# A change to a kernel

A Trainium2 kernel in raw Bass. Each change is traced through the code before it is run; then its result is given, and at the end why.

## The inputs

From the reference program:

~~~python
D_MODEL = 1024
BATCH = 1
SEQ = 256
DEPTH = 1
MEM_LEN = 256
HEAD_DIM = 64
N_HEADS = D_MODEL // HEAD_DIM
N_KV_GROUPS = 4
HEADS_PER_GROUP = N_HEADS // N_KV_GROUPS
CMP_BLOCK = 32
CMP_STRIDE = 16
SEL_BLOCK = 64
SEL_TOP_N = 16
WINDOW = 512
Q_BLOCK = 128
SEL_Q_CHUNK = 16
CONV_CH = D_MODEL
CONV_WIDTH = 31
X_HEADS = 4
X_HEAD_DIM = D_MODEL // X_HEADS
D_FF = int(math.ceil(8 * D_MODEL / 3 / 256)) * 256
REL_BUCKETS = 32
REL_MAX_DIST = 128
EPS = 1e-6
SPLIT_SIZES = (
    2 * CONV_CH,
    N_HEADS * HEAD_DIM,
    N_KV_GROUPS * HEAD_DIM,
    N_KV_GROUPS * HEAD_DIM,
    N_KV_GROUPS * HEAD_DIM,
    N_KV_GROUPS * HEAD_DIM,
    N_KV_GROUPS * HEAD_DIM,
    N_KV_GROUPS * HEAD_DIM,
    3 * N_HEADS,
    D_MODEL,
    D_MODEL,
)
N_IN = sum(SPLIT_SIZES)
SPLIT_POINTS = tuple(int(v) for v in np.cumsum(SPLIT_SIZES)[:-1])
D_MIX = D_MODEL
D_A = D_MIX // 2
D_B = D_MIX - D_A
A_GROUPS = 8
A_GROUP_DIM = D_A // A_GROUPS
CHUNK = 128
B_HEADS = 8
N_KEYS = 128
def setup_inputs(seed=0):
    out = dict(first_inputs(seed))
    for name, value in second_inputs(seed + 1).items():
        if name != "x":
            out[name + "_2"] = value
    return out
def setup_inputs(seed=0):
    import zlib
    import numpy as np
    out = dict(_drawn_inputs(seed))
    spreads = {}
    factors = {'norm_mix_g': 3.104,
     'conv_ln_g': 2.726,
     'norm_x_g': 6.649,
     'ln_v_g_2': 10.55,
     'ln_v_b_2': 9.861,
     'b_spatial_2': 10.412,
     'out_norm_a_g_2': 10.774,
     'out_norm_b_g_2': 10.305,
     'norm2_g_2': 9.936,
     'final_norm_g_2': 8.178,
     'conv_dw_b': 3.234,
     'conv_ln_b': 4.726,
     'norm_ffn_g': 4.305}
    for name, (base, spread) in spreads.items():
        noise = np.random.default_rng([zlib.crc32(name.encode()), seed]).standard_normal(out[name].shape)
        drawn = base * np.exp(spread * noise) if base else spread * noise
        out[name] = __import__('jax').numpy.asarray(drawn.astype(out[name].dtype))
    for name, factor in factors.items():
        out[name] = (out[name] * factor).astype(out[name].dtype)
    return out
~~~

## The kernel

This version passes the check below. Parts that the changes do not touch are left out, as marked.

~~~python
from contextlib import ExitStack
import math
import numpy as np
import concourse.bass as bass
from concourse import mybir
F32 = mybir.dt.float32
F32R = mybir.dt.float32r
U32 = mybir.dt.uint32
ALU = mybir.AluOpType
ACT = mybir.ActivationFunctionType
AX = mybir.AxisListType.X
P = 128
S = 256
TT = S // P
SHIFTS = 16
D = 1024
KC = D // P
RING = 4
# ... lines 19 to 21 left out
G, R, HD = 4, 4, 64
# ... lines 23 to 25 left out
NCMP = (S - CMP_BLOCK) // CMP_STRIDE + 1
XH, XHD = 4, 256
# ... lines 28 to 42 left out
(G_MIX, G_X, G_FFN, G_FINAL, G_NORM1, G_NORM2, CONV_B, CONV_LNG, CONV_LNB, G_OUT2, G_BOTH) = range(11)
def build(nc, stream, xT_d, memT_d, cols_d, dw_d, onehot_d, relb_d, pos_d, w1_d, w2_d, ident_d, iota_d,
          lnv_d, rope_d, wsT_d, bs_d, lc_d, skT_d, fg_d, out_d):
    ctx = ExitStack()
    with ctx:
        def sb(name, shape, dt=F32):
            return ctx.enter_context(nc.sbuf_tensor(name, shape, dt))
        def sem(name):
            return ctx.enter_context(nc.semaphore(name))
        raw = sb("ring_raw", [P, RING, D])
        w_hi = sb("ring_hi", [P, RING, D], F32R)
        w_lo = sb("ring_lo", [P, RING, D], F32R)
        a_hi = sb("operand_hi", [P, KC, S], F32R)
        a_lo = sb("operand_lo", [P, KC, S], F32R)
        h_hi = sb("hidden_hi", [P, 2, S], F32R)
        h_lo = sb("hidden_lo", [P, 2, S], F32R)
        arena = sb("arena", [P, P * S])
        ident = sb("ident", [P, P])
        ones = sb("ones_mean", [P, P])
        cols = sb("gain_columns", [P, 11, KC])
# ... lines 63 to 67 left out
        mx = sb("row_max", [P, 2, 6])
        sums = sb("row_sum", [P, 2, 6])
        rinv = sb("row_scale", [P, 2, 6])
# ... lines 71 to 80 left out
        xT = at(0, KC, S)
# ... lines 82 to 84 left out
        qT = at(8192, KC, S)
# ... lines 86 to 93 left out
        vx = at(25600, TT, D)
# ... lines 95 to 110 left out
        xprob = at(29936, 2, 512)
        xpT = at(4096, 2, 512)
# ... lines 113 to 149 left out
        bank = [ctx.enter_context(nc.psum_tensor(f"bank{b}", [P, 512], F32)) for b in range(8)]
# ... lines 151 to 154 left out
        unit_done = sem("unit_done")
        bank_free = [sem(f"bank_free{b}") for b in range(8)]
# ... lines 157 to 169 left out
        opnd_hi = sem("opnd_hi")
        opnd_ready = sem("opnd_ready")
# ... lines 172 to 191 left out
        conv_act = sem("conv_act")
        y_ready = sem("y_ready")
        xs = sem("xs")
        xs_max = sem("xs_max")
        xs_rinv = sem("xs_rinv")
# ... lines 197 to 202 stand in the diff
        stat_std = sem("stat_std")
        ln2 = sem("ln2")
        mixed = sem("mixed")
        roped = sem("roped")
        qk_t = sem("qk_t")
# ... lines 208 to 224 left out
        fin_copy = sem("fin_copy")
        fin_out = sem("fin_out")
        fg_in = sem("fg_in")
        stored = sem("stored")
        U = FIRST
        (O_MEM, O_MIX, O_CONV, O_Y, O_X, O_XO, O_FFN, O_2, O_MIX2, O_PEER, O_EXP) = range(11)
        FIRST_USE = [U[n] for n in ("xk", "kc", "pw", "wout", "xq", "xo", "ffn", "ua", "wout2", "wq2", "expert_u")]
        FROM_PSUM = (O_XO, O_MIX2)
        READY = [KC * (k + 1 - sum(f < k for f in FROM_PSUM)) for k in range(11)]
        (N_MIX, N_X, N_FFN, N_2, N_PEER) = range(5)
        SQUARED = [1 + KC * (k - 1) for k in range(6)]
        uses, filled, base = [0] * 8, {}, {}
        def emptied(eng, name):
            b, n = filled[name]
            eng.wait_ge(bank_free[b], n)
        block = ctx.enter_context(nc.Block())
        @block.sync
        def _(sp):
# ... lines 243 to 260 left out
        def _(pe):
            def take(b, name=None):
                if uses[b]:
                    pe.wait_ge(bank_free[b], uses[b])
                uses[b] += 1
                if name is not None:
                    filled[name] = (b, uses[b])
            def drained(*banks):
                for b in banks:
                    pe.wait_ge(bank_free[b], uses[b])
            def unit(u):
                pe.wait_ge(lo_ready, u + 1)
            def three(out, wh, wl, xh, xl, start, stop, **kw):
                pe.matmul(out, wh, xh, start=start, stop=False, **kw)
                pe.matmul(out, wh, xl, start=False, stop=False, **kw)
                return pe.matmul(out, wl, xh, start=False, stop=stop, **kw)
            def chunk_ready(k, c):
                pe.wait_ge(opnd_ready, READY[k] - KC + c + 1)
            def project_cols(u, b, name=None, first=None):
                s = u % RING
                unit(u)
                take(b, name)
                for c in range(KC):
                    c0 = slice(c * P, (c + 1) * P)
                    if first is not None:
                        chunk_ready(first, c)
                    m = three(bank[b][:, 0:S], w_hi[:, s, c0], w_lo[:, s, c0], a_hi[:, c, :], a_lo[:, c, :],
                              c == 0, c == KC - 1)
                m.then_inc(unit_done, 1)
            def project_rows(u0, b, name, first=None):
                for t in range(TT):
                    take(b + t, (name, t))
                for j in range(4):
# ... lines 294 to 306 left out
                    m.then_inc(unit_done, 1)
            def operand(k):
                if k in FROM_PSUM:
                    drained(4, 5, 6, 7)
                else:
                    pe.wait_ge(opnd_ready, READY[k])
            def norm(k, b=3):
                take(b, ("norm", k))
                for c in range(KC):
                    pe.wait_ge(norm_sq, SQUARED[k] + c + 1 if k else 1)
                    m = pe.matmul(bank[b][:, 0:S], ones[:], sq[:, c, :], start=c == 0, stop=c == KC - 1)
                m.then_inc(norm_sum, 1)
# ... lines 319 to 326 left out
            cj = 0
# ... lines 328 to 350 left out
            drained(0)
            take(2, "kcmp")
            pe.matmul(bank[2][:, 0:G * NCMP], w2[0:HD, 0, :], cmid[0:HD, 0, :], start=True, stop=True).then_inc(cmp_o, 1)
            drained(1)
# ... lines 355 to 359 left out
            drained(*range(8))
# ... lines 361 to 385 left out
            def nsa_values(hh):
# ... lines 387 to 397 left out
                pe.matmul(o[r, 0:S], vcmp[0:NCMP, gp, r], pcT[0:NCMP, s, :], start=False, stop=True,
                          skip_group_check=True).then_inc(attended, 1)
# ... lines 400 to 411 left out
            m.then_inc(unit_done, 1)
# ... lines 413 to 415 left out
            drained(4, 5)
            for hh in range(NH):
# ... lines 418 to 422 left out
                project_cols(U["gattn"] + hh, 5, ("gate", hh))
            pe.wait_ge(taps, KC * CONV_W)
            take(0, "cmean")
# ... lines 426 to 429 left out
            take(1, "cvar")
            for c in range(KC):
                m = pe.matmul(bank[1][:, 0:S], ones[:], hf[:, c, :], start=c == 0, stop=c == KC - 1)
            m.then_inc(conv_var, 1)
            for k, name in ((O_CONV, "pw"), (O_Y, "wout")):
                operand(k)
                for n in range(8):
# ... lines 437 to 480 stand in the diff
                    pe.wait_ge(bank_free[b], free)
                for c in range(KC):
                    c0 = slice(c * P, (c + 1) * P)
                    if first is not None:
                        chunk_ready(first, c)
                    m = three(bank[b][:, 0:S], w_hi[:, slot, c0], w_lo[:, slot, c0], a_hi[:, c, :], a_lo[:, c, :],
                              c == 0, c == KC - 1)
                m.then_inc(unit_done, 1)
            def ffn_down(u, slot, f, par, first=False, last=False):
                pe.wait_ge(lo_ready, u + 1)
                pe.wait_ge(hid_ready, f + 1)
                for c in range(KC):
                    c0 = slice(c * P, (c + 1) * P)
                    m = three(bank[c // 2][:, (c % 2) * S:(c % 2 + 1) * S], w_hi[:, slot, c0], w_lo[:, slot, c0],
                              h_hi[:, par, :], h_lo[:, par, :], first and c % 2 == 0, last, skip_group_check=True)
                m.then_inc(unit_done, 1)
# ... lines 497 to 500 left out
                        had = uses[b + n] + (1 if (k + 1) % 2 == 0 else 0) + k // 2
                        ffn_up(i * 12 + (u0 + 2 + 3 * k + n), (u0 + 2 + 3 * k + n) % RING, b + n, i * 2 + had)
                    ffn_down(i * 12 + (u0 + 4 + 3 * k), (u0 + 4 + 3 * k) % RING, i * 4 + k, k % 2, first and k == 0)
            u0 = U["ffn"]
# ... lines 505 to 510 stand in the diff
            with pe.Fori(1, 5) as i:
                ffn_four(i)
            f = FC - 1
            u = u0 + 2 + 3 * (f - 1)
# ... lines 515 to 521 left out
            for n, name in enumerate(("ua", "va", "q2", "k2", "v2")):
                project_rows(U[name], 2 * (n % 2), name, O_2 if n == 0 else None)
                if n == 0:
                    norm(N_2, 7)
            pe.wait_ge(ln2, TT)
            pe.wait_ge(const2_in, 96)
            for t in range(TT):
                take(4 + t, ("mixed", t))
# ... lines 530 to 543 left out
            drained(0, 1, 6, 7)
# ... lines 545 to 552 left out
            for h in range(H2):
# ... lines 554 to 563 left out
                drained(2 + s)
# ... lines 565 to 606 left out
            def expert_up(u, slot, b, free, first=None):
                pe.wait_ge(lo_ready, u + 1)
                pe.wait_ge(bank_free[b], free)
                for c in range(KC):
                    c0 = slice(c * P, (c + 1) * P)
# ... lines 612 to 615 left out
                m.then_inc(unit_done, 1)
# ... lines 617 to 747 left out
        def _(act):
# ... lines 749 to 754 left out
            def hi_to(n):
                for u in range(rounded[0], min(n, UNITS)):
                    hi(u, u % RING)
                rounded[0] = max(rounded[0], n)
            def after(ins):
                ins.then_inc(act_seq, 1)
                seq[0] += 1
                act.wait_ge(act_seq, seq[0])
# ... lines 763 to 765 left out
            def copy_cols(name, n, dst, scale=1.0, func=ACT.Copy):
                from_unit(U[name] + n)
                b, _ = filled[(name, n)]
                act.activation(dst, bank[b][:, 0:S], func, scale=scale).then_inc(bank_free[b], 1)
            def copy_rows(name, first, dst, scale=1.0, func=ACT.Copy):
                from_unit(first + 3)
                for t in range(TT):
                    b, _ = filled[(name, t)]
                    act.activation(dst[t], bank[b][:, :], func, scale=scale).then_inc(bank_free[b], 1)
            def norm(k, b=3):
                act.wait_ge(norm_sum, k + 1)
                act.activation(std[:], bank[b][:, 0:S], ACT.Sqrt, bias=eps[:, 0:1]).then_inc(bank_free[b], 1)
            def squares(c):
                act.activation(sq[:, c, :], xT[:, c, :], ACT.Square).then_inc(norm_sq, 1)
            def residual_squares(name):
                for j in range(KC):
                    hi_to(U[name] + j + RING)
                    emptied(act, (name, j))
                    squares(j)
            def scaled_operand(k, gain):
                operand(k, lambda c: xT[:, c, :], lambda c: None, scale=lambda c: cols[:, gain, c:c + 1])
            def operand(k, source, ready, first=0, scale=None):
                hi_to(FIRST_USE[k] + RING - 1)
                act.wait_ge(unit_done, FIRST_USE[k]) if FIRST_USE[k] else None
                for c in range(KC):
                    ready(c)
                    act.activation(a_hi[:, c, :], source(c), ACT.Copy, scale=1.0 if scale is None else scale(c))\
                       .then_inc(opnd_hi, 1)
            def normed_operand(k, n):
                operand(k, lambda c: hf[:, c, :], lambda c: act.wait_ge(norm_out, KC * n + c + 1))
# ... lines 796 to 798 left out
            operand(O_MEM, lambda c: hf[:, c, :], lambda c: act.wait_ge(mem_in, 16))
            act.wait_ge(x_in, 16)
            act.activation(sq, xT, ACT.Square).then_inc(norm_sq, 1)
# ... lines 802 to 804 left out
            act.activation(brow[0:NH, 0:S], bank[2][0:NH, 0:S], ACT.Copy).then_inc(bank_free[2], 1)
# ... lines 806 to 814 left out
            for j in range(KC):
# ... lines 816 to 818 left out
                b, _ = filled[("uconv", 2 * j + 1)]
# ... lines 820 to 831 left out
            for odd in range(2):
                r = slice(odd * HD, (odd + 1) * HD)
                k4 = bank[2][r, 0:G * NCMP].rearrange("p (a o n) -> p a o n", a=2, o=2)[:, :, odd, :]
                ins = act.activation(kcmp[r, :].rearrange("p (a n) -> p a n", a=2), k4, ACT.Copy)
            ins.then_inc(bank_free[2], 1)
# ... lines 837 to 839 left out
            def nsa_exp(hh):
                s = hh % 2
                act.wait_ge(biased, hh + 1)
                for b in range(3):
                    for t in range(TT):
# ... lines 845 to 847 left out
                        ins = act.activation(v, v, ACT.Exp, bias=mx[:, s, k:k + 1], accum_out=sums[:, s, k:k + 1])
                ins.then_inc(exped, 1)
            from_unit(U["gates"])
            for t in range(TT):
                b, _ = filled[("gates", t)]
# ... lines 853 to 858 left out
            def gate_copy(n):
                act.wait_ge(unit_done, U["gattn"] + n + 1)
                dst = gatt[:, n, :] if n < KC else gcon[:, n - KC, :]
                act.activation(dst, bank[5][:, 0:S], ACT.Copy).then_inc(bank_free[5], 1)
            for hh in range(NH):
# ... lines 864 to 867 left out
                act.activation(pT[:, s, 0, :], bank[2][:, 0:384], ACT.Copy).then_inc(bank_free[2], 1)
                act.activation(pT[:, s, 1, :], bank[3][:, 0:384], ACT.Copy).then_inc(bank_free[3], 1)
                act.activation(pcT[0:NCMP, s, :], bank[6 + s][0:NCMP, 0:S], ACT.Copy).then_inc(bank_free[6 + s], 1)
# ... lines 871 to 876 left out
            emptied(act, ("gate", NH - 1))
# ... lines 878 to 881 left out
            for c in range(KC):
                act.wait_ge(conv_ln, c + 1)
                act.activation(sq[:, c, :], hf[:, c, :], ACT.Silu, bias=cols[:, CONV_LNB, c:c + 1]).then_inc(conv_act, 1)
            operand(O_CONV, lambda c: sq[:, c, :], lambda c: act.wait_ge(conv_act, c + 1))
            hi_to(U["wout"] + RING - 1)
            operand(O_Y, lambda c: hf[:, c, :], lambda c: act.wait_ge(y_ready, c + 1))
            residual_squares("wout")
            scaled_operand(O_X, G_X)
            norm(N_X)
            def x_exp(h):
                s = h % 2
                act.wait_ge(xs_max, h + 1)
# ... lines 894 to 921 stand in the diff
                act.activation(act2[:, par, :], act2[:, par, :], ACT.Silu).then_inc(silu_done, 1)
            def ffn_hi(par, f):
                act.wait_ge(ffn_prod, f + 1)
# ... lines 925 to 930 stand in the diff
            with act.Fori(0, 5) as i:
                for k in range(4):
                    u, par = u0 + 2 + 3 * k, (k + 1) % 2
                    hi(i * 12 + (u + 3), (u + 3) % RING)
# ... lines 935 to 941 left out
            hi_to(u + RING)
            ffn_silu(1, n0[2] + 1 + f // 2)
            hi_to(u + 1 + RING)
            ffn_hi(1, f)
            hi_to(U["ua"] + RING - 1)
            for b in range(4):
                emptied(act, ("ffn", b))
                for c in (2 * b, 2 * b + 1):
                    squares(c)
# ... lines 951 to 958 left out
            def copy_scaled(name, dst, col, func=ACT.Copy):
                from_unit(U[name] + 3)
                for t in range(TT):
                    b, _ = filled[(name, t)]
                    act.activation(dst[:, t, :], bank[b][:, :], func, scale=col[:, t:t + 1]).then_inc(bank_free[b], 1)
# ... lines 964 to 969 left out
            for n in range(2):
                for half in range(2):
                    act.wait_ge(qk_t, 2 * n + half + 1)
                    act.activation(qk2T[:, n, 2 * half:2 * half + 2, :].rearrange("p a b -> p (a b)"), bank[6 + half][:, :],
                                   ACT.Copy).then_inc(bank_free[6 + half], 1)
            def exp2(h):
                s = h % 2
                act.wait_ge(s2_biased, h + 1)
                for t in range(TT):
                    v = prob2[:, s, t * S:(t + 1) * S]
                    ins = act.activation(v, v, ACT.Exp, bias=mx[:, s, t:t + 1], accum_out=sums[:, s, t:t + 1])
                ins.then_inc(s2_exp, 1)
            exp2(0)
            for h in range(H2):
# ... lines 984 to 989 left out
                act.activation(pT2[:, s, :], bank[2 + s][:, :], ACT.Copy).then_inc(bank_free[2 + s], 1)
            row_std(stat[:, 4:8], TT + 1)
            for c in range(KC):
                act.wait_ge(mix_t, c + 1)
                b, _ = filled[("mixT", c)]
                act.activation(a_hi[:, c, :], bank[b][:, 0:S], ACT.Copy, scale=cols[:, G_OUT2, c:c + 1]).then_inc(opnd_hi, 1)
# ... lines 996 to 1001 left out
            def subkey_copy(hp):
                act.wait_ge(sk_s, hp + 1)
                b, _ = filled[("sk", hp)]
# ... lines 1005 to 1013 left out
            def early_gelu(i, k):
                u = u0 + k
                hi(i * RING + (u + 3), (u + 3) % RING)
                act.wait_ge(unit_done, i * RING + (u + 1))
# ... lines 1018 to 1023 left out
            for t in range(TT):
                act.activation(pick[:, 2, t, :], pick[:, 2, t, :], ACT.Exp, scale=rcol[:, t:t + 1]).then_inc(c_exp, 1)
# ... lines 1026 to 1034 left out
            def late_gelu(i, k):
                u = u0 + k
                hi(i * RING + (u + 3), (u + 3) % RING)
                act.wait_ge(unit_done, i * RING + (u + 1))
# ... lines 1039 to 1076 left out
        def _(dve):
            split_done, seq = [0], [0]
            def lo(u, slot):
                dve.wait_ge(hi_ready, u + 1)
                dve.tensor_tensor(w_lo[:, slot, :], raw[:, slot, :], w_hi[:, slot, :].bitcast(F32), ALU.subtract)\
                   .then_inc(lo_ready, 1)
            def lo_to(n):
                for u in range(split_done[0], min(n, UNITS)):
                    lo(u, u % RING)
                split_done[0] = max(split_done[0], n)
            def after(ins):
                ins.then_inc(dve_seq, 1)
                seq[0] += 1
                dve.wait_ge(dve_seq, seq[0])
# ... lines 1091 to 1093 left out
            def rstd(b_name):
                emptied(dve, b_name)
                after(dve.reciprocal(std[:], std[:]))
# ... lines 1097 to 1101 left out
            def scaled_rest(k, gain):
                lo_to(FIRST_USE[k] + RING - 1)
                for c in range(KC):
                    dve.wait_ge(opnd_hi, KC * k + c + 1)
                    dve.scalar_tensor_tensor(a_lo[:, c, :], xT[:, c, :], cols[:, gain, c:c + 1], a_hi[:, c, :].bitcast(F32),
                                             ALU.mult, ALU.subtract).then_inc(opnd_ready, 1)
# ... lines 1108 to 1114 left out
            def residual(name):
                for j in range(KC):
                    from_unit(U[name] + j)
                    b, _ = filled[(name, j)]
                    dve.tensor_tensor(xT[:, j, :], bank[b][:, 0:S], xT[:, j, :], ALU.add).then_inc(bank_free[b], 1)
                for j in range(KC):
                    emptied(dve, (name, j))
# ... lines 1122 to 1133 left out
            def glu(j):
                dve.wait_ge(unit_done, U["uconv"] + 2 * j + 2)
                emptied(dve, ("uconv", 2 * j + 1))
                b, _ = filled[("uconv", 2 * j)]
# ... lines 1138 to 1140 left out
            def tap(n):
# ... lines 1142 to 1144 left out
                if k == 0:
                    ins = dve.tensor_scalar(cacc[:, c, :], v, w, cols[:, CONV_B, c:c + 1], ALU.mult, ALU.add)
                else:
                    dve.wait_ge(taps, n - 1)
                    ins = dve.scalar_tensor_tensor(cacc[:, c, :], v, w, cacc[:, c, :], ALU.mult, ALU.add)
                ins.then_inc(taps, 1)
# ... lines 1151 to 1162 left out
            def nsa_bias(hh):
# ... lines 1164 to 1167 left out
                for b in range(2):
                    for t in range(TT):
                        n0, n1 = ((0, P), (P, 384))[t]
                        ins = dve.tensor_tensor_reduce(prob[:, s, 384 * b + n0:384 * b + n1], bank[b][:, n0:n1],
                                                       bias[:, hh, P:S] if t == 0 else bias[:, hh, 0:S], 1.0, MAX_FLOOR,
                                                       ALU.add, ALU.max, mx[:, s, 2 * b + t:2 * b + t + 1])
                    ins.then_inc(bank_free[b], 1)
                for t in range(TT):
                    j0 = CMP_BLOCK - 1 + P * (1 - t)
                    ins = dve.tensor_tensor_reduce(prob[:, s, 768 + t * NCMP:768 + (t + 1) * NCMP],
# ... lines 1178 to 1183 left out
                dve.tensor_scalar(mx[:, s, :], mx[:, s, :], -1.0, None, ALU.mult).then_inc(biased, 1)
            def nsa_scale(hh):
# ... lines 1186 to 1190 left out
                dve.tensor_tensor(r3, r3, gates[:, :, hh, :], ALU.mult).then_inc(scale_ready, 1)
            def nsa_out(c):
                dve.wait_ge(attended, 2 * c + 2)
                b, _ = filled[("o", c)]
                dve.tensor_copy(qT[:, c, :], bank[b][:, 0:S]).then_inc(bank_free[b], 1)
# ... lines 1196 to 1227 left out
            emptied(dve, "cmean")
            dve.tensor_tensor(hf, cacc, cacc, ALU.mult).then_inc(conv_cent, 1)
            dve.wait_ge(conv_var, 1)
            rstd("cvar")
            for c in range(KC):
                dve.scalar_tensor_tensor(hf[:, c, :], cacc[:, c, :], cols[:, CONV_LNG, c:c + 1], std[:], ALU.mult, ALU.mult)\
                   .then_inc(conv_ln, 1)
            dve.wait_ge(gate_sig, 2)
            dve.tensor_tensor(qT, qT, gatt, ALU.mult)
            operand_rest(O_CONV, lambda c: sq[:, c, :])
            for j in range(KC):
                from_unit(U["pw"] + j) if j < KC - 1 else (lo_to(U["wout"] + RING - 1), dve.wait_ge(unit_done, U["wout"]))
                b, _ = filled[("pw", j)]
                dve.tensor_tensor(cacc[:, j, :], bank[b][:, 0:S], gcon[:, j, :], ALU.mult).then_inc(bank_free[b], 1)
                emptied(dve, ("pw", j))
                if j == 0:
                    dve.wait_ge(conv_act, KC)
                dve.tensor_tensor(hf[:, j, :], cacc[:, j, :], qT[:, j, :], ALU.add).then_inc(y_ready, 1)
            operand_rest(O_Y, lambda c: hf[:, c, :])
# ... lines 1247 to 1253 stand in the diff
                   .then_inc(bank_free[b], 1)
# ... lines 1255 to 1281 stand in the diff
                dve.tensor_tensor(act2[:, par, :], bank[4 + 2 * par][:, 0:S], std[:], ALU.mult)\
                   .then_inc(bank_free[4 + 2 * par], 1)
            def ffn_gate(u, par, f, n):
                dve.wait_ge(unit_done, u + 2)
                dve.tensor_tensor(gate[:, par, :], bank[5 + 2 * par][:, 0:S], std[:], ALU.mult)\
                   .then_inc(bank_free[5 + 2 * par], 1)
                dve.wait_ge(silu_done, f + 1)
                dve.wait_ge(bank_free[5 + 2 * par], n)
                dve.tensor_tensor(act2[:, par, :], gate[:, par, :], act2[:, par, :], ALU.mult).then_inc(ffn_prod, 1)
            def hidden_rest(par, hi_sem, ready, n):
# ... lines 1292 to 1299 stand in the diff
            with dve.Fori(0, 5) as i:
                for k in range(4):
                    u, par = u0 + 2 + 3 * k, (k + 1) % 2
                    lo(i * 12 + (u + 3), (u + 3) % RING)
                    ffn_pre(i * 12 + u, par)
                    lo(i * 12 + (u + 4), (u + 4) % RING)
                    ffn_gate(i * 12 + u, par, i * 4 + (k + 1), i * 2 + (n0[1 + 2 * par] + 1 + (k + 1) // 2))
                    hidden_rest(par, hid_hi, hid_ready, i * 4 + (k + 2))
                    lo(i * 12 + (u + 5), (u + 5) % RING)
# ... lines 1309 to 1311 left out
            lo_to(u + RING)
            ffn_pre(u, 1)
            ffn_gate(u, 1, f, n0[3] + 1 + f // 2)
            lo_to(u + 1 + RING)
            hidden_rest(1, hid_hi, hid_ready, FC)
            lo_to(U["ua"] + RING - 1)
            dve.wait_ge(unit_done, U["ua"])
            for b in range(4):
                v = xT[:, 2 * b:2 * b + 2, :].rearrange("p a b -> p (a b)")
                dve.tensor_tensor(v, v, bank[b][:, :], ALU.add).then_inc(bank_free[b], 1)
# ... lines 1322 to 1327 left out
            b, _ = filled[("cols", N_2)]
            dve.tensor_tensor(pcol, bank[6][:, 1:2 * TT:2], pcol, ALU.add).then_inc(bank_free[b], 1)
# ... lines 1330 to 1332 left out
            dve.reciprocal(pcol, pcol).then_inc(col_std, 1)
            dve.wait_ge(col_std, 3)
            dve.tensor_scalar(pcolq, pcol, HD2 ** -0.5, None, ALU.mult).then_inc(col_std, 1)
            lo_to(U["ua"] + RING)
            rstd(("norm", N_2))
            for c in range(KC):
                dve.wait_ge(opnd_ready, READY[O_2] - KC + c + 1)
                dve.scalar_tensor_tensor(xT[:, c, :], xT[:, c, :], cols[:, G_FINAL, c:c + 1], std[:], ALU.mult, ALU.mult)
            lo_to(U["va"] + RING)
            dve.wait_ge(unit_done, U["va"] + 1)
# ... lines 1343 to 1353 left out
            for t in range(TT):
# ... lines 1355 to 1357 left out
                dve.tensor_tensor(va[:, t, :], va[:, t, :], lnv[:, 1, :], ALU.add).then_inc(ln2, 1)
                lo_to(U["q2"] + RING + 1 + t)
            for n, (name, rows) in enumerate((("q2", q2), ("k2", k2))):
                for j in range(4):
                    lo_to(U[name] + j + RING)
                for t in range(TT):
                    emptied(dve, (name, t))
                    x3 = rows[:, t, :].rearrange("p (a b) -> p a b", b=32)
                    xh = rows[:, t, :].rearrange("p (h a b) -> p h a b", a=2, b=32)
                    ca = tmpA[:, t, :].rearrange("p (h a b) -> p h a b", a=2, b=32)
                    sa = tmpB[:, t, :].rearrange("p (h a b) -> p h a b", a=2, b=32)
                    for k, dst in enumerate((tmpA, tmpB)):
                        ins = dve.tensor_tensor(dst[:, t, :].rearrange("p (a b) -> p a b", b=32), x3,
# ... lines 1371 to 1373 left out
                    ins = dve.tensor_tensor(xh[:, :, 1, :], ca[:, :, 1, :], sa[:, :, 0, :], ALU.add)
                    if t == 0:
                        after(ins)
                ins.then_inc(roped, 1)
# ... lines 1378 to 1380 left out
            for t in range(TT):
                emptied(dve, ("ua", t))
                dve.wait_ge(mixed, t + 1)
                for g in range(8):
                    g0 = slice(g * 64, (g + 1) * 64)
                    ins = dve.scalar_tensor_tensor(mix[:, 0, t, g0], bank[4 + t][:, g0], bs[:, g:g + 1], ua[:, t, g0],
                                                   ALU.add, ALU.mult)
                ins.then_inc(bank_free[4 + t], 1)
            def bias2(h):
# ... lines 1390 to 1393 left out
                for t in range(TT):
                    ins = dve.tensor_tensor_reduce(prob2[:, s, t * S:(t + 1) * S], bank[s][:, t * S:(t + 1) * S], lc[:, t, :],
                                                   1.0, -3e38, ALU.add, ALU.max, mx[:, s, t:t + 1])
                ins.then_inc(bank_free[s], 1)
                emptied(dve, ("s2", h))
                dve.tensor_scalar(mx[:, s, 0:TT], mx[:, s, 0:TT], -1.0, None, ALU.mult).then_inc(s2_biased, 1)
            bias2(0)
            for h in range(H2):
# ... lines 1402 to 1407 left out
                for t in range(TT):
                    ins = dve.tensor_scalar(mix[:, 1, t, h * HD2:(h + 1) * HD2], bank[4 + s][:, t * HD2:(t + 1) * HD2],
                                            rinv[:, s, t:t + 1], None, ALU.mult)
                ins.then_inc(bank_free[4 + s], 1)
# ... lines 1412 to 1426 left out
            for c in range(KC):
                dve.wait_ge(opnd_hi, KC * O_MIX2 + c + 1)
                b, _ = filled[("mixT", c)]
# ... lines 1430 to 1498 left out
            def weighted(n, token, half, q):
# ... lines 1500 to 1502 left out
                dve.tensor_tensor(v, w, v, ALU.mult).then_inc(bank_free[6 + q], 1)
# ... lines 1504 to 1521 left out
            def hidden_lo(n, par):
                dve.wait_ge(ehid_hi, n + 1)
                dve.tensor_tensor(h_lo[:, par, :], wall[:, bass.ds(n, 1), :].rearrange("p a t -> p (a t)"),
                                  h_hi[:, par, :].bitcast(F32), ALU.subtract).then_inc(ehid_ready, 1)
# ... lines 1526 to 1551 left out
            dve.wait_ge(unit_done, UNITS)
# ... lines 1553 to 1562 left out
            for t in range(TT):
                dve.scalar_tensor_tensor(fin[:, t, :], fin[:, t, :], sums[:, 0, t:t + 1], fg, ALU.mult, ALU.mult).then_inc(fin_out, 1)
def c_units(w):
    k, n = w.shape
    return w.reshape(KC, P, n // P, P).transpose(2, 1, 0, 3).reshape(n // P, P, D)
# ... lines 1568 to 1576 left out
def kernel(**inputs):
# ... lines 1578 to 1581 left out
    feats = np.concatenate([np.arange(h * HD, (h + 1) * HD) for h in heads])
    w = a["w_in"][0]
    cut = np.cumsum([2 * D, NH * HD] + [G * HD] * 6 + [3 * NH, D, D])
    wu, wq, wkc, wvc, wks, wvs, wkw, wvw, wg, wgc, wga = np.split(w, cut[:-1], axis=1)
    glu = np.stack([wu[:, :D].reshape(D, KC, P), wu[:, D:].reshape(D, KC, P)], axis=2).reshape(D, 2 * D)
    wg = wg.reshape(D, 3, NH)[:, [1, 2, 0]][:, :, heads].reshape(D, 3 * NH)
    gates = np.concatenate([wg, np.zeros((D, P - 3 * NH), np.float32)], axis=1)
    xkv, fin, fout = a["xkv_w"][0], a["ffn_in_w"][0], a["ffn_out_w"][0]
    F = FC * P
    fa, fb, fd = c_units(fin[:, :F]), c_units(fin[:, F:]), fout.reshape(FC, P, D)
    ffn = [fa[0], fb[0]]
    for f in range(1, FC):
        ffn += [fa[f], fb[f], fd[f - 1]]
    ffn.append(fd[FC - 1])
    w2i = a["w_in_2"][0]
    eu = a["expert_u_2"][0].reshape(NEXP, P, KC, P).transpose(0, 3, 2, 1).reshape(NEXP, P, D)
    ev = a["expert_v_2"][0].reshape(NEXP, P, D)
    stream = np.concatenate([
# ... lines 1600 to 1606 stand in the diff
        a["norm_mix_g"][0], a["norm_x_g"][0], a["norm_ffn_g"][0], a["final_norm_g"], a["norm1_g_2"][0], a["norm2_g_2"][0],
        a["conv_dw_b"][0], a["conv_ln_g"][0], a["conv_ln_b"][0],
        np.concatenate([a["out_norm_a_g_2"][0], a["out_norm_b_g_2"][0]]))], axis=1)
    onehot = np.zeros((32, 512), np.float32)
    m = np.arange(S)
# ... lines 1612 to 1614 left out
    lc = np.where(seen > 0, np.log(np.maximum(seen, 1)), NEG).astype(np.float32).reshape(TT, P, S).transpose(1, 0, 2)
    inv = (1.0 / (np.float32(10000.0) ** (np.arange(0, HD2, 2, dtype=np.float32) / np.float32(HD2)))).astype(np.float32)
    ang = np.arange(S, dtype=np.float32)[:, None] * inv[None, :]
    rope = np.stack([np.cos(ang), np.sin(ang)], axis=1).astype(np.float32).reshape(TT, P, 2, 32).transpose(1, 0, 2, 3)
    host = {
        "stream": stream, "xT": chunks(a["x"][0].T), "memT": chunks(a["mem"][0].T), "cols": cols,
        "dw": chunks(a["conv_dw_w"][0].T), "onehot": onehot, "relb": a["rel_bias"][:, heads],
        "pos": a["cmp_pos"][0].transpose(0, 2, 1), "w1": a["cmp_w1"][0].reshape(2, CMP_BLOCK // 2, P, HD).transpose(0, 2, 1, 3).reshape(2, P, -1), "w2": a["cmp_w2"][0],
        "ident": np.eye(P, dtype=np.float32), "iota": np.tile(np.arange(P, dtype=np.float32), (P, 1)),
# ... lines 1624 to 1636 left out
~~~

## The check

Each version is built for the chip and then run in the instruction-level simulator with its race detector on. The run must end, and the outputs must be finite and agree with the reference within bounds. A version can fail by a data race, a semaphore race, a deadlock, NaN or inf, wrong values, a read of memory that it has not written, or a refusal by the build. The simulator fills memory that was never written with NaN and refuses most reads of bytes that still belong to an earlier tile.

## Change 1, to the kernel above

~~~diff
--- before.py
+++ after.py
@@ -197,6 +197,8 @@
         xs_scaled = sem("xs_scaled")
         xpt = sem("xpt")
         xo_done = sem("xo_done")
+        xo_ready = sem("xo_ready")
+        xo_bank = sem("xo_bank")
         hid_hi = sem("hid_hi")
         hid_ready = sem("hid_ready")
         stat_ready = sem("stat_ready")
@@ -437,44 +439,78 @@
                     project_cols(U[name] + n, 4 + cj % 4, (name, n))
                     cj += 1
             norm(N_X)
-            for n in range(8):
-                project_cols(U["xq"] + n, 4 + cj % 4, ("xq", n), O_X if n == 0 else None)
-                cj += 1
+            def x_query(n):
+                project_cols(U["xq"] + n, 4 + n % 2, ("xq", n), O_X if n == 0 else None)
             def x_scores(h):
-                take(h % 2, ("xs", h))
+                for k in range(2):
+                    emptied(pe, ("xq", 2 * h + k))
+                take(6, ("xs", h))
                 for t in range(TT):
                     for k in range(2):
-                        m = pe.matmul(bank[h % 2][:, t * S:(t + 1) * S], qT[:, 2 * h + k, t * P:(t + 1) * P],
+                        m = pe.matmul(bank[6][:, t * S:(t + 1) * S], qT[:, 2 * h + k, t * P:(t + 1) * P],
                                       kx[:, 2 * h + k, :], start=k == 0, stop=k == 1)
                 m.then_inc(xs, 1)
-            drained(4, 5, 6, 7)
-            x_scores(0)
-            for h in range(XH):
-                if h + 1 < XH:
-                    x_scores(h + 1)
-                s = h % 2
+            def x_transposes(h):
                 pe.wait_ge(xs_scaled, h + 1)
-                take(2 + s, ("xpt", h))
+                take(7, ("xpt", h))
                 for kt in range(2):
                     for t in range(TT):
-                        m = pe.transpose(bank[2 + s][:, kt * S + t * P:kt * S + (t + 1) * P],
-                                         xprob[:, s, t * S + kt * P:t * S + (kt + 1) * P], ident[:])
+                        m = pe.transpose(bank[7][:, kt * S + t * P:kt * S + (t + 1) * P],
+                                         xprob[:, h % 2, t * S + kt * P:t * S + (kt + 1) * P], ident[:])
                 m.then_inc(xpt, 1)
-                drained(2 + s)
+            def x_values(h):
+                b0 = 4 if h else 2
+                emptied(pe, ("xpt", h))
+                drained(b0, b0 + 1)
+                if h >= 2:
+                    pe.wait_ge(xo_ready, 2 * h)
                 for k in range(2):
-                    b = 4 + cj % 4
-                    cj += 1
-                    take(b, ("xo_in", 2 * h + k))
                     d0 = h * XHD + k * P
                     for kt in range(2):
-                        m = pe.matmul(bank[b][:, 0:S], vx[:, kt, d0:d0 + P], xpT[:, s, kt * S:(kt + 1) * S],
+                        m = pe.matmul(bank[b0 + k][:, 0:S], vx[:, kt, d0:d0 + P], xpT[:, h % 2, kt * S:(kt + 1) * S],
                                       start=kt == 0, stop=kt == 1)
                     m.then_inc(xo_done, 1)
-            operand(O_XO)
-            for n in range(8):
-                project_cols(U["xo"] + n, 4 + cj % 4, ("xo", n))
-                cj += 1
-            norm(N_FFN)
+            def x_out(n):
+                u = U["xo"] + n
+                unit(u)
+                pe.wait_ge(xo_ready, max(n + 1, 2))
+                if n == 0:
+                    for b in range(4):
+                        take(b, ("xo", b))
+                xh, xl = (h_hi, h_lo) if n < 2 else (a_hi, a_lo)
+                for c in range(KC):
+                    c0 = slice(c * P, (c + 1) * P)
+                    m = three(bank[c // 2][:, (c % 2) * S:(c % 2 + 1) * S], w_hi[:, u % RING, c0], w_lo[:, u % RING, c0],
+                              xh[:, n, :], xl[:, n, :], n == 0 and c % 2 == 0, n == KC - 1, skip_group_check=True)
+                    if n == KC - 1 and c in (1, 3, 5):
+                        m.then_inc(xo_bank, 1)
+                m.then_inc(unit_done, 1)
+            x_query(0)
+            x_query(1)
+            x_query(2)
+            x_scores(0)
+            x_query(3)
+            x_query(4)
+            x_transposes(0)
+            x_scores(1)
+            x_query(5)
+            x_values(0)
+            x_query(6)
+            x_transposes(1)
+            x_scores(2)
+            x_query(7)
+            x_out(0)
+            x_values(1)
+            x_transposes(2)
+            x_scores(3)
+            x_out(1)
+            x_values(2)
+            x_out(2)
+            x_transposes(3)
+            x_out(3)
+            x_values(3)
+            for n in range(4, 8):
+                x_out(n)
             def ffn_up(u, slot, b, free, first=None):
                 pe.wait_ge(lo_ready, u + 1)
                 if free is not None:
@@ -505,6 +541,7 @@
             base["ffn"] = uses[4:8]
             ffn_up(u0, u0 % RING, 4, uses[4], O_FFN)
             ffn_up(u0 + 1, (u0 + 1) % RING, 5, uses[5])
+            norm(N_FFN)
             for b in range(4):
                 take(b, ("ffn", b))
             ffn_four(0, True)
@@ -894,28 +931,50 @@
                 if h >= 2:
                     act.wait_ge(xpt, h - 1)
                 for t in range(TT):
-                    ins = act.activation(xprob[:, s, t * S:(t + 1) * S], bank[s][:, t * S:(t + 1) * S], ACT.Exp,
+                    ins = act.activation(xprob[:, s, t * S:(t + 1) * S], bank[6][:, t * S:(t + 1) * S], ACT.Exp,
                                          bias=mx[:, s, t:t + 1], accum_out=sums[:, s, t:t + 1])
-                ins.then_inc(bank_free[s], 1)
-            hi_to(U["xo"] + RING - 1)
-            x_exp(0)
-            for h in range(XH):
-                s = h % 2
-                if h + 1 < XH:
-                    x_exp(h + 1)
+                ins.then_inc(bank_free[6], 1)
+            def x_copy(h):
                 act.wait_ge(xpt, h + 1)
                 if h >= 2:
                     act.wait_ge(xo_done, 2 * (h - 1))
-                act.activation(xpT[:, s, :], bank[2 + s][:, :], ACT.Copy).then_inc(bank_free[2 + s], 1)
+                act.activation(xpT[:, h % 2, :], bank[7][:, :], ACT.Copy).then_inc(bank_free[7], 1)
+            def x_hi(h):
                 for k in range(2):
                     c = 2 * h + k
                     act.wait_ge(xo_done, c + 1)
-                    b, _ = filled[("xo_in", c)]
-                    act.activation(a_hi[:, c, :], bank[b][:, 0:S], ACT.Copy).then_inc(opnd_hi, 1)
-            residual_squares("xo")
-            scaled_operand(O_FFN, G_FFN)
-            emptied(act, ("xq", 7))
-            norm(N_FFN)
+                    dst = h_hi if h == 0 else a_hi
+                    act.activation(dst[:, c, :], bank[(4 if h else 2) + k][:, 0:S], ACT.Copy).then_inc(opnd_hi, 1)
+            q0, o0 = U["xq"] + RING + 1, U["xo"] + RING + 1
+            hi_to(q0 + 2)
+            x_exp(0)
+            hi_to(q0 + 4)
+            x_copy(0)
+            x_exp(1)
+            hi_to(q0 + 5)
+            x_hi(0)
+            hi_to(q0 + 6)
+            x_copy(1)
+            x_exp(2)
+            hi_to(o0)
+            x_hi(1)
+            x_copy(2)
+            x_exp(3)
+            hi_to(o0 + 1)
+            x_hi(2)
+            hi_to(o0 + 2)
+            x_copy(3)
+            hi_to(o0 + 3)
+            x_hi(3)
+            hi_to(U["ffn"] + RING - 1)
+            act.wait_ge(unit_done, U["ffn"] - 1)
+            for c in range(KC):
+                emptied(act, ("xo", c // 2))
+                if c == KC - 1:
+                    act.wait_ge(unit_done, U["ffn"])
+                act.activation(a_hi[:, c, :], xT[:, c, :], ACT.Copy, scale=cols[:, G_FFN, c:c + 1]).then_inc(opnd_hi, 1)
+            for c in range(KC):
+                squares(c)
             u0 = U["ffn"]
             def ffn_silu(par, n):
                 act.wait_ge(bank_free[4 + 2 * par], n)
@@ -925,6 +984,8 @@
                 act.activation(h_hi[:, par, :], act2[:, par, :], ACT.Copy).then_inc(hid_hi, 1)
             n0 = base["ffn"]
             hi(u0 + RING - 1, (u0 + RING - 1) % RING)
+            emptied(act, ("xq", 7))
+            norm(N_FFN)
             ffn_silu(0, n0[0] + 1)
             hi(u0 + RING, (u0 + RING) % RING)
             ffn_hi(0, 0)
@@ -1247,7 +1308,7 @@
             residual("wout")
             scaled_rest(O_X, G_X)
             rstd(("norm", N_X))
-            for j in range(8):
+            def x_evict(j):
                 from_unit(U["xq"] + j)
                 b, _ = filled[("xq", j)]
                 dve.scalar_tensor_tensor(qT[:, j, :], bank[b][:, 0:S], XHD ** -0.5, std[:], ALU.mult, ALU.mult)\
@@ -1255,27 +1316,70 @@
             def x_max(h):
                 s = h % 2
                 dve.wait_ge(xs, h + 1)
-                after(dve.tensor_reduce(mx[:, s, 0:TT], bank[s][:, :].rearrange("p (a b) -> p a b", a=TT), AX, ALU.max))
+                after(dve.tensor_reduce(mx[:, s, 0:TT], bank[6][:, :].rearrange("p (a b) -> p a b", a=TT), AX, ALU.max))
                 dve.tensor_scalar(mx[:, s, 0:TT], mx[:, s, 0:TT], -1.0, None, ALU.mult).then_inc(xs_max, 1)
-            lo_to(U["xo"] + RING - 1)
-            x_max(0)
-            for h in range(XH):
-                s = h % 2
-                if h + 1 < XH:
-                    x_max(h + 1)
+            def x_inverse(h):
                 emptied(dve, ("xs", h))
                 if h >= 2:
                     dve.wait_ge(xs_scaled, h - 1)
-                dve.reciprocal(rinv[:, s, 0:TT], sums[:, s, 0:TT]).then_inc(xs_rinv, 1)
+                dve.reciprocal(rinv[:, h % 2, 0:TT], sums[:, h % 2, 0:TT]).then_inc(xs_rinv, 1)
+            def x_lo(h):
                 for k in range(2):
                     c = 2 * h + k
                     dve.wait_ge(opnd_hi, KC * O_XO + c + 1)
-                    b, _ = filled[("xo_in", c)]
-                    dve.tensor_tensor(a_lo[:, c, :], bank[b][:, 0:S], a_hi[:, c, :].bitcast(F32), ALU.subtract)\
-                       .then_inc(bank_free[b], 1)
-            residual("xo")
-            scaled_rest(O_FFN, G_FFN)
-            rstd(("norm", N_FFN))
+                    xh, xl = (h_hi, h_lo) if h == 0 else (a_hi, a_lo)
+                    dve.tensor_tensor(xl[:, c, :], bank[(4 if h else 2) + k][:, 0:S], xh[:, c, :].bitcast(F32), ALU.subtract)\
+                       .then_inc(xo_ready, 1)
+            for j in range(3):
+                x_evict(j)
+            x_max(0)
+            lo_to(U["xq"] + 3 + RING)
+            x_inverse(0)
+            x_evict(3)
+            x_evict(4)
+            x_max(1)
+            lo_to(U["xq"] + 5 + RING)
+            x_inverse(1)
+            x_evict(5)
+            lo_to(U["xq"] + 6 + RING)
+            x_lo(0)
+            x_evict(6)
+            x_max(2)
+            lo_to(U["xq"] + 7 + RING)
+            x_inverse(2)
+            x_evict(7)
+            lo_to(U["xo"] + RING)
+            lo_to(U["xo"] + 1 + RING)
+            x_lo(1)
+            x_max(3)
+            x_inverse(3)
+            lo_to(U["xo"] + 2 + RING)
+            x_lo(2)
+            lo_to(U["xo"] + 3 + RING)
+            lo_to(U["xo"] + 4 + RING)
+            x_lo(3)
+            lo_to(U["ffn"] + RING - 1)
+            def x_residual(b):
+                if b < 3:
+                    dve.wait_ge(xo_bank, b + 1)
+                else:
+                    dve.wait_ge(unit_done, U["ffn"])
+                v = xT[:, 2 * b:2 * b + 2, :].rearrange("p a b -> p (a b)")
+                dve.tensor_tensor(v, v, bank[b][:, :], ALU.add).then_inc(bank_free[b], 1)
+            def x_rest(b):
+                emptied(dve, ("xo", b))
+                for c in (2 * b, 2 * b + 1):
+                    dve.wait_ge(opnd_hi, KC * O_FFN + c + 1)
+                    dve.scalar_tensor_tensor(a_lo[:, c, :], xT[:, c, :], cols[:, G_FFN, c:c + 1], a_hi[:, c, :].bitcast(F32),
+                                             ALU.mult, ALU.subtract).then_inc(opnd_ready, 1)
+            x_residual(0)
+            x_residual(1)
+            x_rest(0)
+            x_residual(2)
+            x_rest(1)
+            x_residual(3)
+            x_rest(2)
+            x_rest(3)
             u0, n0 = U["ffn"], base["ffn"]
             def ffn_pre(u, par):
                 dve.wait_ge(unit_done, u + 1)
@@ -1292,8 +1396,9 @@
                 dve.wait_ge(hi_sem, n)
                 dve.tensor_tensor(h_lo[:, par, :], act2[:, par, :], h_hi[:, par, :].bitcast(F32), ALU.subtract)\
                    .then_inc(ready, 1)
+            lo(u0 + RING - 1, (u0 + RING - 1) % RING)
+            rstd(("norm", N_FFN))
             ffn_pre(u0, 0)
-            lo(u0 + RING - 1, (u0 + RING - 1) % RING)
             ffn_gate(u0, 0, 0, n0[1] + 1)
             lo(u0 + RING, (u0 + RING) % RING)
             hidden_rest(0, hid_hi, hid_ready, 1)
@@ -1600,7 +1705,7 @@
         c_units(xkv[:, :D]), r_units(xkv[:, D:D + 512]), r_units(xkv[:, D + 512:]), c_units(wkc), c_units(wvc),
         c_units(glu), c_units(wq[:, feats]), c_units(wks), c_units(wkw), c_units(gates),
         r_units(np.concatenate([wvs, wvw], axis=1)), c_units(wga[:, feats]), c_units(wgc[:, feats]),
-        c_units(a["conv_pw_w"][0][:, feats]), c_units(a["w_out"][0][feats]), c_units(a["xq_w"][0]), c_units(a["xo_w"][0]),
+        c_units(a["conv_pw_w"][0][:, feats]), c_units(a["w_out"][0][feats]), c_units(a["xq_w"][0]), a["xo_w"][0].reshape(KC, P, D),
         np.stack(ffn)] + [r_units(w2i[:, 512 * n:512 * (n + 1)]) for n in range(5)] + [
         c_units(a["w_out_2"][0]), c_units(a["w_query_2"][0]), eu, ev])
     cols = np.stack([chunks(v)[:, :, 0] for v in (
~~~

### Trace

1. Hunks in order.
- Semaphores `xo_ready` and `xo_bank` are added.
- PE: xq goes to banks 4/5, scores to bank 6, transposes to bank 7, values to banks 2/3 (h=0) or 4/5. The xo projection becomes K-outer, accumulating in banks 0-3, interleaved by hand.
- PE: `norm(N_FFN)` (bank 3) moves behind the first two `ffn_up`.
- ACT: exp reads bank 6, `x_copy` reads bank 7, `x_hi` writes `h_hi[0,1]` or `a_hi[2..7]`. An explicit `hi_to` schedule, the O_FFN operand, then squares follow.
- ACT: `emptied ("xq", 7)` and `norm(N_FFN)` move after `hi(u0+3)`.
- DVE: `x_evict`, `x_max`, `x_inverse`, `x_lo`, `x_residual` and `x_rest` replace the old loops. `lo(u0+3)` moves before `ffn_pre`, and `rstd` now stands between the two.
- Host: `xo_w` is packed as `reshape(KC, P, D)`.

2. Weight layout. Unit n holds rows nP..nP+127 with all 1024 output columns. `x_out(n)` uses `w[:, c0]` as stationary and `xh[:, n, :]` as moving, so chunk c gains W[n rows, c cols]^T x_n. Over n=0..7 this is the full product. The shape (8,128,1024) equals the other units' shape. Correct.

3. Accumulation bits. `start` is true only for n==0 with c even. The Trainium skill's PSUM page says that a first matmul clears the bits of its whole bank. Chunk c=1 with start False therefore finds clear bits and overwrites; n=1..7 add. The even chunk's bits are cleared only before its own write. V1, T2, S3, V2, T3 and V3 fall between x_out trips, but target banks 4-7 only, so no open group in banks 0-3 is cleared.

4. Banks 2/3. `norm(N_X)` took bank 3; `x_values(0)` calls `drained(2, 3)`, satisfied by ACT's norm. V0 does no `take`. Can `x_out(0)` overwrite before its readers finish? It waits `xo_ready >= 2`; both increments come from DVE after `opnd_hi`, so ACT and DVE reads of both banks are over. Closed.

5. Banks 4/5. V1 runs `drained(4, 5)`, which covers xq 6 and 7. V2 adds `xo_ready >= 4`, the end of `x_lo(1)`; V3 waits 6. The `uses[4]` wait of `ffn_up(u0)` does not cover V3, but `x_out(7)` waited `xo_ready >= 8` earlier on PE. V steps neither take nor free, so `base["ffn"]` still matches the semaphores.

6. Banks 6/7. S(h) takes bank 6; `x_max` reads, then `xs_max`, then exp frees once. T(h) takes bank 7 and `x_copy(h)` frees it. ACT and DVE reads of bank 6 are ordered by `xs_max`, so no collision.

7. Double buffers. `x_exp(2)` rewrites `xprob[0]` after `xpt >= 1`. `x_copy(2)` rewrites `xpT[0]` after `xo_done >= 2`, both V0 groups. `x_max(2)` rewrites `mx[0]` after `xs >= 3`, which needed bank 6 freed by exp(1), behind exp(0). `rinv[0]` waits `xs_scaled >= 1`. Safe.

8. Operand buffers. Does `x_hi(1)` write `a_hi[2,3]` while a query still reads it? It waits `xo_done >= 3`, from V1, which PE issues after `x_query(7)`. The skill's TensorE page says that MATMULs complete in program order. `x_hi(0)`, which comes before that point, goes to `h_hi`, and `x_out` selects `h_hi` for n<2. For O_FFN, ACT waits `unit_done >= U["ffn"] - 1` (x_out 0..6 complete), and c=7 waits `U["ffn"]`. `a_lo` follows `opnd_hi`. FFN's own `h_hi` write comes later than that wait. Any earlier readers of `h_hi` are in omitted lines.

9. Counts. `opnd_hi`: 40 before O_XO, x_hi adds 8, and `x_lo` waits 41..48; `x_rest` waits 49..56. `READY[6]` = 8*(7-1) = 48: five operands give 40 and `x_rest` adds 8; x_lo no longer frees banks or touches this count. `norm_sq`: `SQUARED[2]` = 9, so waits 10..17; 1+8 were given and eight more follow. Dropping 24 steps from `cj` leaves it unchanged modulo 4.

10. Deadlock: number xq units 0..7, xo 8..15, ffn from 16. `hi` itself is omitted; slot reuse takes unit u after u-4. `from_unit` is omitted too; the pre-change pairing of `residual` with `hi_to(U[name] + j + RING)` shows it can require no lo beyond u+3.
- Start: ACT `hi_to(7)` needs Q2. DVE evicts 0..2 and needs lo up to 5, then `x_max(0)`; S0 needs evicts 0 and 1.
- ACT exp(0), then `hi_to(9)` needs Q4; Q4's bank 4 was freed by evict(2). DVE evict(4) needs lo 7, available after Q3. T0 needs `x_inverse(0)`, which precedes evict(3).
- S1 needs evict(3). ACT copy(0), exp(1); DVE lo 8, inverse(1), evict(5); V0 follows Q5; `hi_to(10)` needs Q5.
- Middle: `x_hi(0)`, `x_lo(0)`, evict(6), `x_max(2)`. S2 needs evicts 4 and 5. `hi_to(11)` needs Q6. `x_inverse(2)` needs exp(2), which follows copy(1) of T1. All available.

11. Second half.
- O0 has lo 8 and `xo_ready` 2. `hi_to(13)` needs O0, issued by PE before V1. DVE takes lo 11 and 12, then `x_lo(1)`, `x_max(3)`.
- S3 follows T2, which needs inverse(2) and copy(1), then evict(7). ACT copy(2), exp(3).
- `hi_to(14)` needs O1; V2 needs `xo_ready` 4. `x_hi(2)`, then `hi_to(15)` needs O2. T3 needs inverse(3), done. copy(3), then `hi_to(16)` needs O3.
- V3 needs `xo_ready` 6 from `x_lo(2)`, which DVE does before lo 14. `x_lo(3)` follows lo 15; O4..O7 then run on 5..8. No cycle.

12. Tail. `xo_bank` gets +1 at n==7 for c=1,3,5, each the last write to banks 0,1,2; bank 3 uses `unit_done`. DVE reads bank 0 while PE writes bank 1: different banks. `x_residual(b)` covers chunks 2b, 2b+1, matching `c // 2`. `x_rest(b)` waits `emptied` before rereading xT, and ACT waits the same count.

13. FFN start. PE does ffn_up 0 and 1, then norm takes bank 3 after `x_residual(3)`; `("ffn", 3)` waits for ACT's free of norm. ACT: squares, `hi(u0+3)` needs x_out(7), norm. DVE: `lo(u0+3)` after that hi, then `rstd`, then `ffn_pre`. ACT overwrites `std` only after xq 7 is evicted. No cycle. `sq` is in omitted lines; if it overlaps `xpT`, V3's reads are finished by `unit_done >= U["ffn"] - 1`.

14. Legality. New ACT and DVE operations read PSUM or SBUF and write SBUF; two-input DVE operations have at most one PSUM input. Two more semaphores are a small growth.

15. No fault is found. The riskiest access is the rewrite of `a_hi[2,3]` by `x_hi(1)` while queries share the buffer, closed by `act.wait_ge(xo_done, c + 1)` behind `x_query(7)`. The hand-ordered schedule also closes. Residual risk sits in omitted lines, such as a use of `("xo", 7)` elsewhere. The forecast is a pass.

Verdict before the run: it passes the check (chance of passing: 87 in 100).

### Result

The version passed the check. It also gave the right result on a Trainium2 chip.

## Why change 1 passed

A near version failed with a data race:

~~~text
PsumBankConflict: PSUM bank conflict (core 0): Activation READ(bank2) and the earlier PE WRITE(bank2) both use PSUM bank 2, partitions 0-31, and nothing orders them: the earlier instruction is PE instruction #2454 and engine Activation is only synchronized with PE instructions through #2452.
Prior Instruction I-2970 :  PE Matmult out=[dt.float32@bank2_set+256:[[512, 128], [1, 256]]] in=[dt.float32@arena_set+4352:[[32768, 128], [1, 256]], dt.float32@arena_set+26752:[[32768, 128], [1, 128]]] start_tensor_calc=False stop_tensor_calc=True tile_size=(128, 128) tile_position=(0, 0)  update:S[xo_done]++1
[cut]
~~~

From that version to this one (the hunks that bear on the fault; 3 others are left out):

~~~diff
--- before.py
+++ after.py
@@ -233,5 +233,4 @@
         FIRST_USE = [U[n] for n in ("xk", "kc", "pw", "wout", "xq", "xo", "ffn", "ua", "wout2", "wq2", "expert_u")]
         FROM_PSUM = (O_XO, O_MIX2)
-        XO_IN = (2, 4, 5, 4)
         READY = [KC * (k + 1 - sum(f < k for f in FROM_PSUM)) for k in range(11)]
         (N_MIX, N_X, N_FFN, N_2, N_PEER) = range(5)
@@ -461,13 +460,13 @@
                 m.then_inc(xpt, 1)
             def x_values(h):
-                b = XO_IN[h]
+                b0 = 4 if h else 2
                 emptied(pe, ("xpt", h))
-                drained(b)
-                if h == 3:
-                    pe.wait_ge(xo_ready, 4)
+                drained(b0, b0 + 1)
+                if h >= 2:
+                    pe.wait_ge(xo_ready, 2 * h)
                 for k in range(2):
                     d0 = h * XHD + k * P
                     for kt in range(2):
-                        m = pe.matmul(bank[b][:, k * S:(k + 1) * S], vx[:, kt, d0:d0 + P], xpT[:, h % 2, kt * S:(kt + 1) * S],
+                        m = pe.matmul(bank[b0 + k][:, 0:S], vx[:, kt, d0:d0 + P], xpT[:, h % 2, kt * S:(kt + 1) * S],
                                       start=kt == 0, stop=kt == 1)
                     m.then_inc(xo_done, 1)
@@ -946,5 +945,5 @@
                     act.wait_ge(xo_done, c + 1)
                     dst = h_hi if h == 0 else a_hi
-                    act.activation(dst[:, c, :], bank[XO_IN[h]][:, k * S:(k + 1) * S], ACT.Copy).then_inc(opnd_hi, 1)
+                    act.activation(dst[:, c, :], bank[(4 if h else 2) + k][:, 0:S], ACT.Copy).then_inc(opnd_hi, 1)
             q0, o0 = U["xq"] + RING + 1, U["xo"] + RING + 1
             hi_to(q0 + 2)
@@ -1332,5 +1329,5 @@
                     dve.wait_ge(opnd_hi, KC * O_XO + c + 1)
                     xh, xl = (h_hi, h_lo) if h == 0 else (a_hi, a_lo)
-                    dve.tensor_tensor(xl[:, c, :], bank[XO_IN[h]][:, k * S:(k + 1) * S], xh[:, c, :].bitcast(F32), ALU.subtract)\
+                    dve.tensor_tensor(xl[:, c, :], bank[(4 if h else 2) + k][:, 0:S], xh[:, c, :].bitcast(F32), ALU.subtract)\
                        .then_inc(xo_ready, 1)
             for j in range(3):
~~~

The easiest place to break is the handoff of a value result. `x_values` signals `xo_done` once per chunk, and `x_hi` starts on chunk c at `act.wait_ge(xo_done, c + 1)`, while PE may still be writing the other chunk. That is sound only because each chunk has its own bank: `bank[b0 + k][:, 0:S]`, read as `bank[(4 if h else 2) + k]`.

The near version put both chunks in `bank[b][:, k * S:(k + 1) * S]`, with `XO_IN = (2, 4, 5, 4)`. Its message names the two engines and bank 2, and prints the PE instruction. The PE write goes to `bank2_set+256` and reads arena offset 26752 = 25600 + 1024 + 128 (kt=1, d0=128) and 4352 = 4096 + 256. So it is the last matmul of h=0, k=1, PE #2454. Activation was synchronized only through #2452. The ACT instruction is not printed; it is likely the k=0 copy in `x_hi(0)`.

The rule is in the message and the PSUM page: disjoint columns of one bank and quadrant still collide.

Reuse is held as well: `x_out(0)` waits for `xo_ready` 2 before taking banks 2 and 3, and `x_values` waits for 4 and 6 at h=2 and h=3 before rewriting banks 4 and 5.

The trace in hindsight. The forecast was right. 

Steps 4 and 5 closed the reuse of banks 2 to 5, with `xo_ready` 2, 4 and 6 recounted, and steps 10 and 11 closed the hand-made order. Step 12 applied the different-banks test to `x_residual`. No step applied it to `x_hi` reading chunk k=0 while PE writes k=1, where the near version failed; step 15 ranked the `a_hi[2,3]` rewrite as riskiest instead.

Step 10 inferred `hi` and `from_unit` from left-out lines, step 8 left earlier `h_hi` readers open, and step 13 was conditional on where `sq` lies. The passing runs show no fault from these for this version.

To carry over. When a change lets a reader start after each half of a PE result, check that the halves lie in different PSUM banks, because a per-half semaphore does not order the reader against PE's next write to the same bank and quadrant.
